# RWKV-7 turn: block-diagonal chunk maps so each state step is one 128-row matmul, with the tail chunk's output product issued earlier

A Trainium2 kernel in raw Bass, reviewed for correctness before it was run.

## The reference

~~~python
import math, functools
import jax, jax.numpy as jnp
from jax import lax
import numpy as np
D_MODEL = 2048
BATCH = 1
SEQ = 512
DEPTH = 1
DEC_BATCH = 8
DEC_SEQ = 4
PAST_LEN = 4096
PAGE_SIZE = 128
N_META = 16
NORM_EPS = 1e-6
A_WIDTH = D_MODEL
A_HEAD = 64
A_HEADS = A_WIDTH // A_HEAD
DECAY_LORA = max(32, int(round(1.8 * D_MODEL ** 0.5 / 32)) * 32)
AAA_LORA = max(32, int(round(1.8 * D_MODEL ** 0.5 / 32)) * 32)
LNX_EPS = 64e-5
B_HEADS = 4
B_KDIM = D_MODEL // 2
B_VDIM = D_MODEL
B_HK = B_KDIM // B_HEADS
B_HV = B_VDIM // B_HEADS
GATE_LORA = 16
GATE_TAU = 16.0
CHUNK = 64
SHIFT_COLS = 3 * A_WIDTH + DECAY_LORA + AAA_LORA
SHIFT_SPLITS = (A_WIDTH, 2 * A_WIDTH, 3 * A_WIDTH, 3 * A_WIDTH + DECAY_LORA)
REST_SIZES = (A_WIDTH, B_KDIM, B_KDIM, B_VDIM, GATE_LORA, B_VDIM, D_MODEL, D_MODEL)
REST_SPLITS = tuple(int(i) for i in np.cumsum(REST_SIZES)[:-1])
N_COLS = SHIFT_COLS + sum(REST_SIZES)
kernel_name = "hybrid_rwkv7_gla_gated_decoder_step"
def _rms_norm(x, g):
    xf = x.astype(jnp.float32)
    y = xf * lax.rsqrt(jnp.mean(xf * xf, axis=-1, keepdims=True) + NORM_EPS)
    return (y * g.astype(jnp.float32)).astype(x.dtype)
def _rwkv7_branch(zs, za, state, buf, mu, w0, w2, a0, a2, k_k, k_a, r_k, lnx_w, lnx_b):
    n, t, _ = zs.shape
    f32 = jnp.float32
    zf = zs.astype(f32)
    prev = jnp.concatenate([buf[:, None, :].astype(f32), zf[:, :-1]], axis=1)
    xs = zf + (prev - zf) * mu.astype(f32)
    r, k, v, w_lo, a_lo = jnp.split(xs, SHIFT_SPLITS, axis=-1)
    w = -jax.nn.softplus(-(w0 + jnp.tanh(w_lo) @ w2)) - 0.5
    decay = jnp.exp(-jnp.exp(w))
    a = jax.nn.sigmoid(a0 + a_lo @ a2)
    hd = lambda u: u.reshape(n, t, A_HEADS, A_HEAD)
    kk = hd(k * k_k)
    kk = kk / jnp.maximum(jnp.sqrt(jnp.sum(kk * kk, axis=-1, keepdims=True)), 1e-12)
    k = k * (1.0 + (a - 1.0) * k_a)
    r, k, v, decay, a = hd(r), hd(k), hd(v), hd(decay), hd(a)
    a_vec = -kk
    b_vec = kk * a
    def step(S, inp):
        r_t, w_t, k_t, v_t, a_t, b_t = inp
        sa = jnp.einsum('nhvk,nhk->nhv', S, a_t)
        S = S * w_t[:, :, None, :] + sa[..., None] * b_t[:, :, None, :] + v_t[..., None] * k_t[:, :, None, :]
        return S, jnp.einsum('nhvk,nhk->nhv', S, r_t)
    seq = tuple(jnp.swapaxes(u, 0, 1) for u in (r, decay, k, v, a_vec, b_vec))
    s_fin, y = lax.scan(step, state.astype(f32), seq)
    y = jnp.swapaxes(y, 0, 1)
    mean = jnp.mean(y, axis=-1, keepdims=True)
    var = jnp.mean(jnp.square(y - mean), axis=-1, keepdims=True)
    y = ((y - mean) * lax.rsqrt(var + LNX_EPS)).reshape(n, t, A_WIDTH) * lnx_w + lnx_b
    bonus = jnp.sum(r * k * r_k.astype(f32), axis=-1, keepdims=True) * v
    y = (y + bonus.reshape(n, t, A_WIDTH)) * jax.nn.silu(za.astype(f32))
    return y.astype(zs.dtype), s_fin, zs[:, -1]
def _gla_branch(q, k, v, g_lo, zb, state, gk_w2, gk_b, norm_w, front):
    n, t, _ = q.shape
    f32 = jnp.float32
    g = jax.nn.log_sigmoid(g_lo.astype(f32) @ gk_w2 + gk_b) / GATE_TAU
    q = q.astype(f32) * (B_HK ** -0.5)
    total = front + t
    c = min(CHUNK, total)
    n_chunks = -(-total // c)
    back = n_chunks * c - total
    def prep(u, d):
        u = jnp.pad(u.astype(f32), ((0, 0), (front, back), (0, 0)))
        return u.reshape(n, n_chunks, c, B_HEADS, d).transpose(1, 0, 3, 2, 4)
    mask = jnp.tril(jnp.ones((c, c), dtype=bool))[:, :, None]
    def step(S, inp):
        qc, kc, vc, gc = inp
        b = jnp.cumsum(gc, axis=2)
        o = jnp.einsum('nhtk,nhkv->nhtv', qc * jnp.exp(b), S)
        diff = b[:, :, :, None, :] - b[:, :, None, :, :]
        dec = jnp.exp(jnp.where(mask, diff, -jnp.inf))
        att = jnp.einsum('nhtk,nhsk,nhtsk->nhts', qc, kc, dec)
        o = o + jnp.einsum('nhts,nhsv->nhtv', att, vc)
        b_last = b[:, :, -1:, :]
        S = S * jnp.exp(b_last)[:, :, 0, :, None] + jnp.einsum('nhsk,nhsv->nhkv', kc * jnp.exp(b_last - b), vc)
        return S, o
    s_fin, o = lax.scan(step, state.astype(f32), (prep(q, B_HK), prep(k, B_HK), prep(v, B_HV), prep(g, B_HK)))
    o = o.transpose(1, 0, 3, 2, 4).reshape(n, n_chunks * c, B_HEADS, B_HV)[:, front:front + t]
    o = o * lax.rsqrt(jnp.mean(o * o, axis=-1, keepdims=True) + NORM_EPS) * norm_w.astype(f32)
    o = o.reshape(n, t, B_VDIM) * jax.nn.silu(zb.astype(f32))
    return o.astype(zb.dtype), s_fin
def _trunk(x, st_rwkv, st_shift, st_gla, gla_front, params):
    (norm_pre, w_in, rwkv_mu, rwkv_w0, rwkv_w2, rwkv_a0, rwkv_a2, rwkv_k_k, rwkv_k_a, rwkv_r_k,
     rwkv_lnx_w, rwkv_lnx_b, gla_gk_w2, gla_gk_b, gla_norm_w, w_out, norm_post) = params
    new_r, new_s, new_g = [], [], []
    for l in range(DEPTH):
        h = _rms_norm(x, norm_pre[l])
        z = h @ w_in[l]
        zs = z[..., :SHIFT_COLS]
        za, qb, kb, vb, glo, zb, ga, gb = jnp.split(z[..., SHIFT_COLS:], REST_SPLITS, axis=-1)
        oa, sr, ss = _rwkv7_branch(zs, za, st_rwkv[l], st_shift[l], rwkv_mu[l], rwkv_w0[l], rwkv_w2[l],
                                   rwkv_a0[l], rwkv_a2[l], rwkv_k_k[l], rwkv_k_a[l], rwkv_r_k[l],
                                   rwkv_lnx_w[l], rwkv_lnx_b[l])
        ob, sg = _gla_branch(qb, kb, vb, glo, zb, st_gla[l], gla_gk_w2[l], gla_gk_b[l], gla_norm_w[l], gla_front)
        m = jax.nn.sigmoid(ga) * oa + jax.nn.sigmoid(gb) * ob
        x = x + _rms_norm(m @ w_out[l], norm_post[l])
        new_r.append(sr.astype(x.dtype))
        new_s.append(ss.astype(x.dtype))
        new_g.append(sg.astype(x.dtype))
    return x, jnp.stack(new_r), jnp.stack(new_s), jnp.stack(new_g)
def setup_inputs(seed: int = 0) -> dict:
    key = jax.random.key(seed)
    ks = jax.random.split(key, 24)
    nrm = lambda k, s, sc: jax.random.normal(k, s, jnp.float32) * sc
    D = D_MODEL
    return {
        "x_prompt": nrm(ks[0], (BATCH, SEQ, D), 1.0),
        "x_sample": nrm(ks[1], (DEC_BATCH, DEC_SEQ, D), 1.0),
        "state_rwkv": nrm(ks[2], (DEPTH, DEC_BATCH, A_HEADS, A_HEAD, A_HEAD), 0.5),
        "state_shift": nrm(ks[3], (DEPTH, DEC_BATCH, SHIFT_COLS), 1.0),
        "state_gla": nrm(ks[4], (DEPTH, DEC_BATCH, B_HEADS, B_HK, B_HV), 1.0),
        "meta_tokens": nrm(ks[5], (N_META, D), 1.0),
        "norm_pre": 1.0 + nrm(ks[6], (DEPTH, D), 0.05),
        "w_in": nrm(ks[7], (DEPTH, D, N_COLS), D ** -0.5),
        "rwkv_mu": jax.random.uniform(ks[8], (DEPTH, SHIFT_COLS), jnp.float32, 0.0, 1.0),
        "rwkv_w0": jax.random.uniform(ks[9], (DEPTH, A_WIDTH), jnp.float32, -6.0, 0.0),
        "rwkv_w2": nrm(ks[10], (DEPTH, DECAY_LORA, A_WIDTH), DECAY_LORA ** -0.5),
        "rwkv_a0": nrm(ks[11], (DEPTH, A_WIDTH), 0.1),
        "rwkv_a2": nrm(ks[12], (DEPTH, AAA_LORA, A_WIDTH), AAA_LORA ** -0.5),
        "rwkv_k_k": 0.85 + nrm(ks[13], (DEPTH, A_WIDTH), 0.05),
        "rwkv_k_a": 1.0 + nrm(ks[14], (DEPTH, A_WIDTH), 0.05),
        "rwkv_r_k": nrm(ks[15], (DEPTH, A_HEADS, A_HEAD), 0.1),
        "rwkv_lnx_w": 1.0 + nrm(ks[16], (DEPTH, A_WIDTH), 0.05),
        "rwkv_lnx_b": nrm(ks[17], (DEPTH, A_WIDTH), 0.01),
        "gla_gk_w2": nrm(ks[18], (DEPTH, GATE_LORA, B_KDIM), GATE_LORA ** -0.5),
        "gla_gk_b": nrm(ks[19], (DEPTH, B_KDIM), 0.1),
        "gla_norm_w": 1.0 + nrm(ks[20], (DEPTH, B_HV), 0.05),
        "w_out": nrm(ks[21], (DEPTH, D, D), D ** -0.5),
        "norm_post": 1.0 + nrm(ks[22], (DEPTH, D), 0.05),
    }
def reference(x_prompt, x_sample, state_rwkv, state_shift, state_gla, meta_tokens, norm_pre, w_in, rwkv_mu,
              rwkv_w0, rwkv_w2, rwkv_a0, rwkv_a2, rwkv_k_k, rwkv_k_a, rwkv_r_k, rwkv_lnx_w, rwkv_lnx_b,
              gla_gk_w2, gla_gk_b, gla_norm_w, w_out, norm_post):
    params = (norm_pre, w_in, rwkv_mu, rwkv_w0, rwkv_w2, rwkv_a0, rwkv_a2, rwkv_k_k, rwkv_k_a, rwkv_r_k,
              rwkv_lnx_w, rwkv_lnx_b, gla_gk_w2, gla_gk_b, gla_norm_w, w_out, norm_post)
    dt = x_prompt.dtype
    meta = jnp.broadcast_to(meta_tokens.astype(dt)[None], (x_prompt.shape[0], N_META, D_MODEL))
    xp = jnp.concatenate([meta, x_prompt], axis=1)
    bp = x_prompt.shape[0]
    z_rwkv = jnp.zeros((DEPTH, bp, A_HEADS, A_HEAD, A_HEAD), dt)
    z_shift = jnp.zeros((DEPTH, bp, SHIFT_COLS), dt)
    z_gla = jnp.zeros((DEPTH, bp, B_HEADS, B_HK, B_HV), dt)
    hp, p_rwkv, p_shift, p_gla = _trunk(xp, z_rwkv, z_shift, z_gla, CHUNK - N_META, params)
    y_prompt = hp[:, N_META:]
    y_sample, s_rwkv, s_shift, s_gla = _trunk(x_sample, state_rwkv, state_shift, state_gla, 0, params)
    return (y_prompt, y_sample, p_rwkv, p_shift, p_gla, s_rwkv, s_shift, s_gla)
_drawn_inputs = setup_inputs
def setup_inputs(seed=0):
    import zlib
    import numpy as np
    out = dict(_drawn_inputs(seed))
    spreads = {}
    factors = {'rwkv_lnx_b': 8.0}
    for name, (base, spread) in spreads.items():
        noise = np.random.default_rng([zlib.crc32(name.encode()), seed]).standard_normal(out[name].shape)
        drawn = base * np.exp(spread * noise) if base else spread * noise
        out[name] = __import__('jax').numpy.asarray(drawn.astype(out[name].dtype))
    for name, factor in factors.items():
        out[name] = (out[name] * factor).astype(out[name].dtype)
    return out
~~~

## The kernel before

This version passed the check below.

Parts that the change does not touch are left out, as marked.

~~~python
from contextlib import ExitStack
from itertools import chain
import numpy as np
import concourse.bass as bass
from concourse import mybir
F32 = mybir.dt.float32
F32R = mybir.dt.float32r
I32 = mybir.dt.int32
ACT = mybir.ActivationFunctionType
ALU = mybir.AluOpType
MUL, ADD, SUB, MIN, MAX = ALU.mult, ALU.add, ALU.subtract, ALU.min, ALU.max
ds = bass.ds
P = 128
D = 2048
KT = D // P
META, SEQ, NSEQ, TS = 16, 512, 8, 4
TP = META + SEQ
T = TP + NSEQ * TS
TOK = T - META
HALF = T // 2
C = 64
NC = 9
NF = 8
TAIL = TP - NF * C
NPAIRS = NSEQ // 2
LAST = T - NF * C
GC = 128
GF = 4
GN = GF + 1
HEAD, LORA, GLORA = 64, 96, 16
SHIFT = 3 * D + 2 * LORA
NPAIR = D // P
BH, BK_, BV = 4, 256, 512
COL_ZA = SHIFT
COL_Q = COL_ZA + D
COL_K = COL_Q + D // 2
COL_V = COL_K + D // 2
COL_GLO = COL_V + D
COL_ZB = COL_GLO + GLORA
COL_GA = COL_ZB + D
COL_GB = COL_GA + D
ZW = 1 + TP + NSEQ * (TS + 1)
DV, DS, DG = 55, 10, 5
DED = 2
DCV, DCS, DCG = 66, 24, 3
DECAY = -0.5 * float(np.exp(-0.5))
class Signal:
    def __init__(self, ctx, nc, name, per=0):
        self.sem, self.name, self.per = ctx.enter_context(nc.semaphore(name)), name, per
        self.count = self.bias = 0
    def next(self, i):
        self.count += 1
        return self.at(i, self.count)
    def at(self, i, k):
        assert k + self.bias > 0, self.name
        return i * self.per + (k + self.bias)
    def close(self):
        assert self.count == self.per, (self.name, self.count)
def seqs(ap):
    return ap[:, TP:T].rearrange("p (s t) -> p s t", s=NSEQ)
def build(nc, x_prompt, x_sample, state_rwkv, state_shift, state_gla, meta_tokens, norm_pre, w_in, rwkv_mu, rwkv_w0,
          rwkv_w2, rwkv_a0, rwkv_a2, rwkv_k_k, rwkv_k_a, rwkv_r_k, rwkv_lnx_w, rwkv_lnx_b, gla_gk_w2, gla_gk_b,
          gla_norm_w, w_out, norm_post, y_prompt, y_sample, p_rwkv, p_shift, p_gla, s_rwkv, s_shift, s_gla):
    ctx = ExitStack()
    with ctx:
        def sb(name, shape, dt=F32):
            return ctx.enter_context(nc.sbuf_tensor(name, shape, dt))
        def sig(name, per=0):
            return Signal(ctx, nc, name, per)
        psum = ctx.enter_context(nc.psum_tensor("psum", [P, 8, 512], F32))
# ... lines 71 to 87 left out
        ARENA = (212863 - 71680 - 8192 - 32768 - 1024 - 768 - 192 - 1600 - 1800 - 4480 - 2240 - 16 - 512) // 4
        arena = sb("arena", [P, ARENA])
        ob_dram = nc.dram_tensor("ob_dram", [NPAIR, P, T], F32, kind="Internal").ap()
        m_dram = nc.dram_tensor("m_dram", [NPAIR, P, T], F32, kind="Internal").ap()
# ... lines 92 to 105 left out
        GK_B, NORM_W, MU_LO = 160, 168, 172
        def bc(ap, n, axis=1):
            u = ap.unsqueeze(axis)
            shape = list(u.shape)
# ... lines 110 to 255 left out
        LEVELS = (1, 2, 4, 8, 16, 32, 64, 128)
        MAIN = NF * C
        LAST_HEAD = BH - 1
        SEQ_BANKS = ((4, 5), (7, 3))
# ... lines 260 to 268 left out
        TILES = (D, 0, 2 * D, COL_ZA, COL_GA, COL_GB)
# ... lines 270 to 307 left out
        with nc.Block() as block:
            @block.sync
            def _(sp):
                def low_rank(t, cols):
                    for half in range(2):
                        sp.wait_ge(pb.lo.sem, pb.lo.at(0, 2 * t - 1 + half))
                        for n, col in enumerate(cols):
                            width, rows = (GLORA if n else LORA), slice(half * D // 2, (half + 1) * D // 2)
                            sp.dma_start(raw[half][:, :, n * LORA:n * LORA + width],
                                         w_in[0, rows, col:col + width].rearrange("(k p) c -> p k c", p=P)).then_inc(pb.loaded[half].sem, 16)
                sp.sem_inc(pb.lo.sem, 2)
                for t in range(5):
# ... lines 320 to 326 left out
                    else:
                        sp.dma_start(x[0:TAIL, :], x_prompt[0, SEQ - TAIL:SEQ, :]).then_inc(load_x[t].sem, 16)
                        sp.dma_start(x[TAIL:LAST, :], x_sample.rearrange("s t d -> (s t) d")).then_inc(load_x[t].sem, 16)
                    if t == 2:
                        low_rank(0, (3 * D, COL_GLO))
# ... lines 332 to 351 left out
            def _(pool):
# ... lines 353 to 467 left out
                pool.sem_inc(stored.sem, 1)
                def head_of(i, last=False):
                    restart()
                    mine = g_order
# ... lines 472 to 496 left out
                    for s in range(NSEQ):
# ... lines 498 to 501 left out
                        if s in (1, 3):
                            for before in (s - 1, s):
                                pool.wait_ge(store_s8[before].sem, store_s8[before].at(i, 16))
                                pool.sem_inc(waited.sem, 1)
                                load_state(before + 4)
# ... lines 507 to 522 left out
            def _(act):
# ... lines 524 to 569 left out
                def evacuate(i, t, half):
# ... lines 571 to 580 left out
                    act.wait_ge(pc.evacuated.sem, pc.evacuated.next(i))
                def gate_bias(i, mine, head, n):
                    gk_x.count = 2 * head + n
                    act.wait_ge(gk_done.sem, gk_done.at(i, 2 * head + n + 1))
                    for half in range(2):
                        act.sem_inc(waited.sem, 1)
                        signal = gk_x if half else mine
                        activation(b_g[n][:, half * HALF:(half + 1) * HALF], bank[6 - 2 * n + half][:, 0:HALF], ACT.Identity,
                                   bias=params[:, ds(2 * i + (GK_B + 2 * head + n), 1)]).then_inc(signal.sem, 1)
                        act.wait_ge(signal.sem, signal.next(i))
                def gate_logs(i, mine, head):
                    for n in range(2):
                        act.wait_ge(gk_abs.sem, gk_abs.at(i, 2 * head + n + 1))
                        activation(qk[n], qk[n], ACT.Exp, scale=-1.0).then_inc(mine.sem, 1)
                        act.wait_ge(mine.sem, mine.next(i))
# ... lines 596 to 612 left out
                act.wait_ge(masks.sem, masks.count)
                def head_of(i, last=False):
                    restart()
                    mine = s_order
# ... lines 617 to 730 left out
                    act.wait_ge(o_done.sem, o_done.at(i, GN))
                    copy(o_all[:, :, MAIN:T], bank[2][:, 0:4 * LAST].rearrange("p (n t) -> p n t", n=4)).then_inc(o_read.sem, 1)
                    act.wait_ge(o_read.sem, o_read.next(i))
                    activation(sq_tail[:, 0:4 * LAST].rearrange("p (n t) -> p n t", n=4), o_all[:, :, MAIN:T], ACT.Square).then_inc(tail_squared.sem, 1)
                    act.wait_ge(tail_squared.sem, tail_squared.next(i))
                    if not last:
# ... lines 737 to 744 left out
                    act.wait_ge(tail_summed.sem, tail_summed.at(i, 1))
                    activation(rs_tail, bank[3][:, 0:LAST], ACT.Sqrt, scale=16.0 / BV, bias=tiny[:, 3:4]).then_inc(tail_root.sem, 1)
                    act.wait_ge(tail_root.sem, tail_root.next(i))
                    if not last:
# ... lines 749 to 754 left out
            def _(dve):
# ... lines 756 to 811 left out
                pc.split_lo(dve, i, mine, 1)
                def gate_abs(i, head, n):
                    gk_abs.count = 2 * head + n
                    dve.wait_ge(gk_x.sem, gk_x.at(i, 2 * head + n + 1))
                    stt(out=qk[n], in0=b_g[n], scalar=-1.0, in1=b_g[n], op0=MUL, op1=MAX).then_inc(gk_abs.sem, 1)
                    dve.wait_ge(gk_abs.sem, gk_abs.next(i))
                def gate_scan(i, mine, head, n):
                    dve.wait_ge(gk_ln.sem, gk_ln.at(i, 2 * head + n + 1))
                    stt(out=exp_[n], in0=b_g[n], scalar=0.0, in1=qk[n], op0=MIN, op1=SUB).then_inc(mine.sem, 1)
                    dve.wait_ge(mine.sem, mine.next(i))
# ... lines 822 to 833 left out
                def head_of(i, last=False):
                    restart()
                    mine = v_order
                    def take(level):
# ... lines 838 to 841 left out
                        signal = mine if w else level_taken
                        dve.copy_predicated(att[:, 0:GF, :], bc(m, GF).bitcast(I32), bank[2].rearrange("p (c t) -> p c t", c=GF)).then_inc(signal.sem, 1)
                        dve.wait_ge(signal.sem, signal.next(i))
                        if w:
# ... lines 846 to 848 left out
                    def diff(level):
                        L = LEVELS[level]
# ... lines 851 to 855 left out
                    def factors(level):
                        L = LEVELS[level]
                        for n in range(2):
                            dve.wait_ge(level_exp.sem, level_exp.at(i, 2 * level + n - 1))
                            for h, x in enumerate((k_g[n], q_g[n])):
                                signal = level_ready if n and h else mine
                                tt(blocks(qk[n], L)[:, :, h, :], blocks(exp_[n], L)[:, :, h, :], blocks(x, L)[:, :, h, :], MUL).then_inc(signal.sem, 1)
                                dve.wait_ge(signal.sem, signal.next(i))
                    def rows(n):
                        dve.wait_ge(v_turned.sem, v_turned.at(i, n + 1))
                        for b in range(2):
# ... lines 867 to 1018 left out
                    dve.wait_ge(mine.sem, mine.next(i))
                    tt(gz_tail, gz_tail, bc(rs_tail, 4), MUL).then_inc(mine.sem, 1)
                    dve.wait_ge(mine.sem, mine.next(i))
                    tt(gz_tail, gz_tail, params[:, NORM_W:NORM_W + 4].unsqueeze(2).to_broadcast([P, 4, LAST]), MUL).then_inc(mine.sem, 1)
                    dve.wait_ge(mine.sem, mine.next(i))
                    tt(o_all[:, :, MAIN:T], o_all[:, :, MAIN:T], gz_tail, MUL).then_inc(merged.sem, 1)
# ... lines 1025 to 1031 left out
            def _(pe):
# ... lines 1033 to 1066 left out
                pe.wait_ge(pb.evacuated.sem, pb.evacuated.at(0, 2))
                def gate_logits(i, head, n):
                    if n == 0:
                        pe.wait_ge(load_gk.sem, load_gk.at(i, 16 * head + 16))
                        pe.sem_inc(waited.sem, 1)
                        if head:
# ... lines 1073 to 1097 left out
                def head_of(i, last=False):
# ... lines 1099 to 1102 left out
                    def gram_level(level):
                        L = LEVELS[level]
# ... lines 1105 to 1272 left out
            @block.vector
            def _(dve):
                for s in own_signals[2::4]:
                    dve.sem_clear(s.sem)
            @block.sync
            def _(sp):
                for s in own_signals[3::4]:
                    sp.sem_clear(s.sem)
        scope.close()
        ar = Arena()
        ar.at = 2 * ZW
        v_pad = ar(C + NC * C)
        early = ar.at
        k_t, r_t, cum, a_t, kk_t, exc, sq, e_t, lw = (ar(T) for _ in range(9))
        middle = ar.at
        ar.at = early
        n_d, t_d, x2, t2, t_full, inv = (ar(NC, C) for _ in range(6))
        af = ar(NC, P)
        assert ar.at <= middle
        ar.at = early
        p_t = ar(2, NC, C)
        m_t, n_t = ar(NC, C), ar(NC, C)
        assert ar.at <= early + 4 * NC * C
        ar.at = middle
        bonus, gate, y_t, tg, ob = (ar(T) for _ in range(5))
        a_r, b_k = ar(NC, P), ar(NC, P)
        gram = ar(NC, 2, P)
        state8_in = gram[:, 0:4].rearrange("p c h t -> p (c h t)").rearrange("p (s k) -> p s k", s=NSEQ)
        slots = gram.rearrange("p c h t -> p (c h) t")
        uv = ar(NC, P)
        causal = ar(2, P)
        lower = ar(2, C)
        block16 = ar(C)
        eye2 = ar(C)
        member = ar(9)
        states = ar(NC, C)
        uv_tail = ar(P)
        s8, s8_new = ar(NSEQ, C), ar(NSEQ, C)
        a8 = ar(640)
        uv8 = [ar(NSEQ, C) for _ in range(2)]
        decays = ar(NC + NSEQ)
        a8g = a8[:, 0:NC * C].rearrange("p (g t) -> p g t", g=NC)
        state_out = ar(NC, P)
        assert ar.at <= lora_first
        v_order, s_order, g_order = sig("d_vector", DV), sig("d_scalar", DS), sig("d_pool", DG)
        s_first, v_first, g_first = sig("d_scalar_first"), sig("d_vector_first"), sig("d_pool_first")
        seeded, shifted, saved = sig("d_seeded", 3), sig("d_shifted", 3), sig("d_saved", 3)
        low_done, low_read = sig("d_low_done", 2), sig("d_low_read", 2)
        k_squared, square_sum, key_norm = sig("d_k_squared", 1), sig("d_square_sum", 1), sig("d_key_norm", 1)
        cum_ready, exps = sig("d_cum", 1), sig("d_exps", 3)
        rk_ready, rk_sum, bonus_done = sig("d_rk", 1), sig("d_rk_sum", 1), sig("d_bonus", 1)
        products, tanh_gate = sig("d_products", 1), sig("d_tanh_gate", 2)
        decays_ready, a8_ready = sig("d_decays", 1), sig("d_a8", 1)
        gram_done, gram_read, v_turned, v_read = sig("d_gram_done", 3), sig("d_gram_read", 3), sig("d_v_turned", 3), sig("d_v_read", 3)
        bk_turned, bk8_read, bk_read = sig("d_bk_turned", 1), sig("d_bk8_read", 1), sig("d_bk_read", 1)
        s8_turned, s8_ready = sig("d_s8_turned", 1), sig("d_s8_ready", 1)
        inv_mm, inv_a, inv_b, inv_ready = sig("d_inverse_products", 10), sig("d_inverse_scalar", 5), sig("d_inverse_vector", 9), sig("d_inverse_start", 1)
        t_done, a_rows_done, from_v_done = sig("d_t_done", 1), sig("d_a_rows_done", 1), sig("d_from_v_done", 1)
        af_read, af_ready = sig("d_af_read", 2), sig("d_af_ready", 1)
        pq_done, p_ready, q_ready, tail_ready = sig("d_pq_done", 1), sig("d_p_ready", 1), sig("d_q_ready", 1), sig("d_uv_tail", 1)
        map_done, gain_done, map_ready, gain_ready, r_ready = sig("d_map_done", 1), sig("d_gain_done", 1), sig("d_map", 1), sig("d_gain", 1), sig("d_r_seen", 1)
        y_state, y_ready, s_done, s_ready = sig("d_y_state", 1), sig("d_y_ready", 1), sig("d_s_done", NF), sig("d_s_ready", NF)
        uv8_ready = sig("d_uv8", 2)
        s8_done, s8_next = sig("d_s8_done", 1), sig("d_s8_next", 1)
        mean_done, centred, squared, var_done, root = sig("d_mean_done", 1), sig("d_centred", 1), sig("d_squared", 1), sig("d_var_done", 1), sig("d_root", 1)
# ... lines 1338 to 1346 left out
        M_EARLY = 4
# ... lines 1348 to 1372 left out
        LAST_TURN = NPAIR - 1
        CROSSED = 4
        CHUNK_ORDER = (4, 0, 5, 1, 6, 2, 7, 3, 8)
# ... lines 1376 to 1378 left out
        MERGE_AT = 4
# ... lines 1380 to 1385 left out
        with nc.Block() as block:
# ... lines 1387 to 1397 left out
            def _(pool):
                def seed(eng, i, mine, t):
                    seeded.count = t if t < 6 else t - 3
                    first = (16, 0, 32)[t % 6] + t // 6
                    pool.tensor_copy(shift_buffers(z_[t % 2])[:, :, 0],
                                     shift_in[:, 0:384].rearrange("p (s j) -> p s j", j=48)[:, :, ds(i + first, 1)].rearrange(
                                         "p s j -> p (s j)")).then_inc(seeded.sem, 1)
                    eng.wait_ge(seeded.sem, seeded.next(i))
                def open_turn(i, mine, t):
                    save(pool, i, mine, t)
                    save(pool, i, mine, t + 1)
                    pool.wait_ge(shifted.sem, shifted.at(i, 1 + t // 2))
                    pool.sem_inc(waited.sem, 1)
                    seed(pool, i, mine, t + 2)
                def load_lora(at):
                    for n, w in enumerate((rwkv_w2, rwkv_a2)):
                        pool.dma_start(lora_w[n][0:LORA, :], w[0, :, at]).then_inc(load_low.sem, 16)
                pool.sem_inc(stored.sem, 1)
                mine, i = g_first, 0
                for t in range(2):
                    pool.memset(z_[t][:, 0:1], 0.0).then_inc(mine.sem, 1)
                    pool.wait_ge(mine.sem, mine.next(i))
                    seed(pool, i, mine, t)
                mine = masks
                for tile in (a_r[:, NF, :], b_k[:, NF, :], v_pad, a8):
                    pool.memset(tile, 0.0).then_inc(mine.sem, 1)
                    pool.wait_ge(mine.sem, mine.next(i))
                open_turn(i, g_first, 0)
                pool.memset(causal, 1.0).then_inc(mine.sem, 1)
                pool.wait_ge(mine.sem, mine.next(i))
                for half in range(2):
                    rows = slice(64 * half, 64 * half + 64)
                    for n in range(2):
                        m = causal[rows, n, :].rearrange("p (a t) -> p a t", a=2)
                        pool.affine_select(out=m, in_=m, compare_op=ALU.is_ge, fill=0.0, base=-1, pattern=[[1, 2], [1, C]],
                                           channel_multiplier=-1).then_inc(mine.sem, 1)
                        pool.wait_ge(mine.sem, mine.next(i))
                    for a in range(2):
                        m = causal[rows, 1, a * C:a * C + TAIL]
                        pool.affine_select(out=m, in_=m, compare_op=ALU.is_ge, fill=0.0, base=TAIL - 1, pattern=[[0, TAIL]],
                                           channel_multiplier=-1).then_inc(mine.sem, 1)
                        pool.wait_ge(mine.sem, mine.next(i))
                        m = causal[rows, 1, a * C + TAIL:(a + 1) * C].rearrange("p (g u) -> p g u", u=TS)
                        pool.affine_select(out=m, in_=m, compare_op=ALU.is_ge, fill=0.0, base=-TAIL,
                                           pattern=[[-TS, 12], [0, TS]], channel_multiplier=1).then_inc(mine.sem, 1)
                        pool.wait_ge(mine.sem, mine.next(i))
# ... lines 1444 to 1446 left out
                pool.wait_ge(mine.sem, mine.next(i))
                pool.memset(eye2, 0.0).then_inc(mine.sem, 1)
                pool.wait_ge(mine.sem, mine.next(i))
                pool.memset(member, 1.0).then_inc(mine.sem, 1)
                pool.wait_ge(mine.sem, mine.next(i))
                for half in range(2):
# ... lines 1453 to 1487 left out
                    pool.wait_ge(mine.sem, mine.next(i))
                def turn_of(i, last=False):
                    recount()
                    mine = g_order
# ... lines 1492 to 1517 left out
                    pool.tensor_copy(a8[:, C + TAIL:C + TAIL + (C + TS) * NSEQ].rearrange("p (s x) -> p s x", x=C + TS)[:, :, 0:TS],
                                     a_r[:, NF, TAIL:TAIL + NSEQ * TS].rearrange("p (s t) -> p s t", s=NSEQ)).then_inc(a8_ready.sem, 1)
                    pool.wait_ge(a8_ready.sem, a8_ready.next(i))
                    pool.sem_inc(waited.sem, 1)
# ... lines 1522 to 1544 left out
            def _(act):
                act.sem_inc(out_read.sem, 1)
                def evacuate(eng, i, mine, t):
# ... lines 1548 to 1552 left out
                    to_shift_buffer(eng, i, mine, pd, t, z_[t % 2])
                def turn_of(i, last=False):
                    recount()
                    mine = s_order
# ... lines 1557 to 1603 left out
                    for g in range(3):
                        act.wait_ge(v_turned.sem, v_turned.at(i, g + 1))
                        cs, src = (slice(4 * g, 4 * g + 4), bank[4 + g]) if g < 2 else (slice(NF, NC), bank[3][:, P:2 * P])
                        if g == 2:
                            act.wait_ge(gram_read.sem, gram_read.at(i, 3))
                        nc.scalar.copy(uv[C:P, cs, :], src[C:P].rearrange("p (c k) -> p c k", k=P)).then_inc(v_read.sem, 1)
                        act.wait_ge(v_read.sem, v_read.next(i))
                    pd.split_hi(act, i, mine, 5)
# ... lines 1612 to 1639 left out
                    act.wait_ge(mine.sem, mine.next(i))
                    nc.scalar.copy(uv[0:C, :, 0:C], pq[:, :, C:P]).then_inc(p_ready.sem, 1)
                    act.wait_ge(p_ready.sem, p_ready.next(i))
                    tanh_gate_of(5, pd.evacuated)
# ... lines 1644 to 1646 left out
                    act.wait_ge(mine.sem, mine.next(i))
                    nc.scalar.copy(y_t[:, NF * C:T], bank[6][:, C:C + LAST]).then_inc(y_ready.sem, 1)
                    act.wait_ge(y_ready.sem, y_ready.next(i))
                    if last:
# ... lines 1651 to 1683 left out
            def _(dve):
# ... lines 1685 to 1691 left out
                def turn_of(i, last=False):
# ... lines 1693 to 1730 left out
                    for part, (x, e, out, sign) in enumerate(((kk_t, exc, a_r, -1.0), (r_t, e_t, a_r, 1.0), (a_t, cum, b_k, 1.0), (k_t, cum, b_k, 1.0))):
# ... lines 1732 to 1734 left out
                        signal = products if part == 3 else mine
                        stt(out=out[:, NF, o:o + LAST], in0=x[:, NF * C:T], scalar=sign, in1=e[:, NF * C:T], op0=MUL, op1=MUL).then_inc(signal.sem, 1)
                        dve.wait_ge(signal.sem, signal.next(i))
                    dve.wait_ge(rk_sum.sem, rk_sum.at(i, 1))
# ... lines 1739 to 1750 left out
                    for g in range(3):
                        dve.wait_ge(gram_done.sem, gram_done.at(i, g + 1))
                        cs, first, n = ((slice(0, 4), 2, 4), (slice(4, 8), 6, 4), (slice(NF, NC), 2, 1))[g]
                        for h in range(2):
                            signal = gram_read if h else mine
                            tt(gram[:, cs, h, :], bank[first + h][:, 0:n * P].rearrange("p (c t) -> p c t", c=n), bc(causal[:, g // 2, :], n), MUL).then_inc(signal.sem, 1)
                            dve.wait_ge(signal.sem, signal.next(i))
                    dve.wait_ge(decays_ready.sem, decays_ready.at(i, 1))
                    dve.wait_ge(t_done.sem, t_done.at(i, 1))
                    tt(t_full[:, 0:NF, :], pair(6, 0, NF).rearrange("p (c t) -> p c t", c=NF), bc(lower[:, 0, :], NF), MUL).then_inc(mine.sem, 1)
                    dve.wait_ge(mine.sem, mine.next(i))
                    tt(t_full[:, NF, :], pair(6, NF, 1), lower[:, 1, :], MUL).then_inc(mine.sem, 1)
                    dve.wait_ge(mine.sem, mine.next(i))
                    tt(t_d, t_full, bc(block16, NC), MUL).then_inc(mine.sem, 1)
                    dve.wait_ge(mine.sem, mine.next(i))
                    for h in range(2):
                        for cs, at in ((slice(0, CROSSED), 64 - 64 * h), (slice(CROSSED, NC), 64 * h)):
                            tt(n_d[at:at + 64, cs], gram[0:64, cs, h, 0:C], bc(block16[0:64], cs.stop - cs.start), MUL).then_inc(mine.sem, 1)
                            dve.wait_ge(mine.sem, mine.next(i))
                    for h in range(2):
                        tt(inv[64 * h:64 * h + 64, 0:CROSSED], gram[0:64, 0:CROSSED, h, 0:C], bc(block16[0:64], CROSSED), MUL).then_inc(mine.sem, 1)
                        dve.wait_ge(mine.sem, mine.next(i))
                    tt(inv[:, 0:CROSSED], inv[:, 0:CROSSED], bc(eye2, CROSSED), ADD).then_inc(mine.sem, 1)
                    dve.wait_ge(mine.sem, mine.next(i))
                    tt(inv[:, CROSSED:NC], n_d[:, CROSSED:NC], bc(eye2, NC - CROSSED), ADD).then_inc(inv_ready.sem, 1)
                    dve.wait_ge(inv_ready.sem, inv_ready.next(i))
                    dve.wait_ge(af_read.sem, af_read.at(i, 2))
                    tt(af[:, NF, C:P], af[:, NF, C:P], bank[5][:, 5 * C:6 * C], ADD).then_inc(af_ready.sem, 1)
                    dve.wait_ge(af_ready.sem, af_ready.next(i))
                    tt(t_full, t_full, bc(eye2, NC), SUB).then_inc(mine.sem, 1)
                    dve.wait_ge(mine.sem, mine.next(i))
                    def both(op, signal):
# ... lines 1783 to 1802 left out
                        cols = slice(half * HALF, (half + 1) * HALF)
                        stt(out=gate[:, cols], in0=tg[:, cols], scalar=1.0, in1=gate[:, cols], op0=ADD, op1=MUL).then_inc(mine.sem, 1)
                        dve.wait_ge(mine.sem, mine.next(i))
                    for n in range(2):
                        dve.wait_ge(inv_mm.sem, inv_mm.at(i, 7 + 2 * n))
                        both(lambda c, b: tt(t2[:, c, :], b(6), bc(eye2, NC), ADD), inv_b)
                        if not last:
                            pd.split_lo(dve, i, mine, 6, halves=(n,))
                        dve.wait_ge(inv_mm.sem, inv_mm.at(i, 8 + 2 * n))
                        both(lambda c, b: tt(inv[:, c, :], inv[:, c, :], b(2), ADD), inv_b)
                    dve.wait_ge(pq_done.sem, pq_done.at(i, 1))
                    pq = psum[0:C, 5:8, :].rearrange("p b (s x) -> p (b s) x", x=P)[:, 0:NC]
                    dve.tensor_copy(p_t[0:C, 1], pq[:, :, 0:C]).then_inc(mine.sem, 1)
                    dve.wait_ge(mine.sem, mine.next(i))
                    dve.tensor_copy(uv[0:C, :, C:P], pq[:, :, C:P]).then_inc(q_ready.sem, 1)
                    dve.wait_ge(q_ready.sem, q_ready.next(i))
                    dve.wait_ge(p_ready.sem, p_ready.at(i, 1))
                    ts(uv_tail, uv[:, NF, :], member[:, 0:1], None, MUL).then_inc(tail_ready.sem, 1)
                    dve.wait_ge(tail_ready.sem, tail_ready.next(i))
                    dve.wait_ge(map_done.sem, map_done.at(i, 1))
                    maps = psum[:, 2:5, :].rearrange("p b (s x) -> p (b s) x", x=P)[:, 0:NC]
                    tt(m_t, maps[:, :, 0:C], bc(eye2, NC), ADD).then_inc(map_ready.sem, 1)
                    dve.wait_ge(map_ready.sem, map_ready.next(i))
                    dve.wait_ge(gain_done.sem, gain_done.at(i, 1))
                    tt(n_t, psum[:, 5:7, :].rearrange("p b x -> p (b x)")[:, 0:NC * C].rearrange("p (c t) -> p c t", c=NC),
                       decays[:, 0:NC].unsqueeze(2).to_broadcast([P, NC, C]), MUL).then_inc(gain_ready.sem, 1)
                    dve.wait_ge(gain_ready.sem, gain_ready.next(i))
                    tt(a_r[:, :, C:P], a_r[:, :, C:P], maps[:, :, C:P], ADD).then_inc(r_ready.sem, 1)
                    dve.wait_ge(r_ready.sem, r_ready.next(i))
                    dve.wait_ge(load_ob.sem, load_ob.at(i, 16))
                    def merge_gate(half):
                        dve.wait_ge(pd.evacuated.sem, pd.evacuated.at(i, 11 + half))
                        cols = slice(half * HALF, (half + 1) * HALF)
                        stt(out=ob[:, cols], in0=tg[:, cols], scalar=1.0, in1=ob[:, cols], op0=ADD, op1=MUL).then_inc(mine.sem, 1)
                        dve.wait_ge(mine.sem, mine.next(i))
                    merge_gate(0)
                    for c in range(1, NC):
                        dve.wait_ge(s_done.sem, s_done.at(i, c))
                        stt(out=states[:, c, :], in0=bank[2][:, 0:C], scalar=decays[:, c:c + 1], in1=n_t[:, c, :], op0=MUL, op1=ADD).then_inc(s_ready.sem, 1)
                        dve.wait_ge(s_ready.sem, s_ready.next(i))
                        if c == MERGE_AT:
                            merge_gate(1)
                    for h in range(2):
                        tt(uv8[h], bc(uv[:, NF, 64 * h:64 * h + 64], NSEQ), member[:, 1:].unsqueeze(2).to_broadcast([P, NSEQ, C]), MUL).then_inc(uv8_ready.sem, 1)
                        dve.wait_ge(uv8_ready.sem, uv8_ready.next(i))
                    dve.wait_ge(s8_done.sem, s8_done.at(i, 1))
# ... lines 1849 to 1886 left out
            def _(pe):
                def turn_of(i, last=False):
# ... lines 1889 to 1942 left out
                    def half_of(c, h, crossed):
                        return head[1 - h if crossed and c < CROSSED else h]
                    def each(b, left, right, signal=None, crossed=(1, 1), keep=False):
                        for c in CHUNK_ORDER:
                            for identity in ((False, True) if keep and c < CROSSED else (False,)):
# ... lines 1948 to 2050 left out
                    run(5)
                    pe.wait_ge(p_ready.sem, p_ready.at(i, 1))
                    pe.sem_inc(waited.sem, 1)
                    pe.wait_ge(q_ready.sem, q_ready.at(i, 1))
                    pe.sem_inc(waited.sem, 1)
                    for c in range(NC):
                        k = C if c < NF else TAIL
                        for h in range(2):
                            m = mm(bank[2 + c // 4][head[h], c % 4 * P:(c % 4 + 1) * P], p_t[0:k, h, c, :], gram[0:k, c, h, :], start=True, stop=True)
                    m.then_inc(map_done.sem, 1)
                    pe.wait_ge(tail_ready.sem, tail_ready.at(i, 1))
                    pe.sem_inc(waited.sem, 1)
                    for c in range(NC):
                        for h in range(2):
                            right = uv[:, c, 64 * h:64 * h + 64] if c < NF else uv_tail[:, 64 * h:64 * h + 64]
                            m = mm(bank[5 + c // NF][head[h], c % NF * C:(c % NF + 1) * C], gram[:, c, h, 0:C], right, start=True, stop=True)
                    m.then_inc(gain_done.sem, 1)
                    for c in range(NF):
                        for h in range(2):
                            mm(bank[7][head[h], c * C:(c + 1) * C], uv[:, c, 64 * h:64 * h + 64], gram[:, c, h, C:P], start=(c == 0), stop=False,
                               skip_group_check=True)
                    run(4)
                    for c in range(1, NC):
                        if c == 1:
                            pe.wait_ge(map_ready.sem, map_ready.at(i, 1))
                            pe.sem_inc(waited.sem, 1)
                            pe.wait_ge(gain_ready.sem, gain_ready.at(i, 1))
                            pe.sem_inc(waited.sem, 1)
                            for h in range(2):
                                mm(bank[6][head[h], C:C + LAST], uv[:, NF, 64 * h:64 * h + 64], gram[:, NF, h, C:C + LAST], start=True, stop=False,
                                   skip_group_check=True)
                            pe.wait_ge(r_ready.sem, r_ready.at(i, 1))
                            pe.sem_inc(waited.sem, 1)
                        else:
                            pe.wait_ge(s_ready.sem, s_ready.at(i, c - 1))
                            pe.sem_inc(waited.sem, 1)
                        for h in range(2):
                            before = n_t[head[h], 0, :] if c == 1 else states[head[h], c - 1, :]
                            m = mm(bank[2][head[h], 0:C], m_t[head[h], c, :], before, start=True, stop=True)
                        m.then_inc(s_done.sem, 1)
                        run(2)
                    for c in range(1, NF):
                        for h in range(2):
                            before = n_t[head[h], 0, :] if c == 1 else states[head[h], c - 1, :]
                            mm(bank[7][head[h], c * C:(c + 1) * C], before, a_r[head[h], c, C:P], start=False, stop=True, skip_group_check=True)
                    for h in range(2):
                        mm(bank[6][head[h], C:C + TAIL], states[head[h], NF - 1, :], a_r[head[h], NF, C:C + TAIL], start=False, stop=False,
                           skip_group_check=True)
                    for s in range(NSEQ):
                        at = TAIL + s * TS
                        for h in range(2):
                            m = mm(bank[6][head[h], C + at:C + at + TS], s8[head[h], s, :], a_r[head[h], NF, C + at:C + at + TS], start=False,
                                   stop=(s == NSEQ - 1), skip_group_check=True)
                    m.then_inc(y_state.sem, 1)
                    run(4)
                    for h in range(2):
                        pe.wait_ge(uv8_ready.sem, uv8_ready.at(i, h + 1))
                        pe.sem_inc(waited.sem, 1)
                        m = mm(bank[3][head[h], :], gram[:, NF, h, 0:C], uv8[h], start=True, stop=True)
                    m.then_inc(s8_done.sem, 1)
                    run(10)
# ... lines 2112 to 2152 left out
        TURNS = NPAIR // 2
        token_rows = [(t, P if t < 4 else NSEQ * TS) for t in range(5)]
        with nc.Block() as block:
# ... lines 2156 to 2170 left out
            def _(pool):
# ... lines 2172 to 2175 left out
                rows = shift_rows.rearrange("j (s c) -> j s c", s=9)
                pool.dma_start(p_shift[0, 0, 0:3 * D].rearrange("(j c) -> j c", c=P), rows[:, 0, :]).then_inc(store_shift.sem, 16)
                for s in range(NSEQ):
                    pool.dma_start(s_shift[0, s, 0:3 * D].rearrange("(j c) -> j c", c=P), rows[:, 1 + s, :]).then_inc(store_shift.sem, 16)
                for j in range(2):
                    cols = slice(3 * D + j * LORA, 3 * D + (j + 1) * LORA)
# ... lines 2182 to 2233 left out
            def _(dve):
# ... lines 2235 to 2240 left out
                def take(g, part):
# ... lines 2242 to 2246 left out
                    dve.tensor_tensor(o_rows[:, rows, col], bank[b][:, 0:2 * P].rearrange("p (a c) -> p a c", a=2),
                                      bc(norm_row[:, col], 2), MUL).then_inc(signal.sem, 1)
                    dve.wait_ge(signal.sem, signal.next(0))
                    if part:
# ... lines 2251 to 2310 left out
def kernel(**inputs):
# ... lines 2312 to 2318 left out
    aps = {name: nc.dram_tensor(f"in_{name}_dram", value.shape, F32, kind="ExternalInput").ap() for name, value in data.items()}
    aps |= {name: nc.dram_tensor(f"out_{name}_dram", shape, F32, kind="ExternalOutput").ap() for name, shape in shapes.items()}
# ... lines 2321 to 2326 left out
~~~

## The change

The serial chain over chunk states is shortened on the tensor engine. The two heads' 64x64 chunk maps are stored as one 128x128 block-diagonal tile per chunk, zeroed once and refilled on the diagonal each turn, so one matmul replaces two per step. The tail chunk's value-times-gram product, which needs neither maps nor gains, is issued before the chain with the other output products, filling time that was spent waiting for the vector engine.

~~~diff
--- before.py
+++ after.py
@@ -39,9 +39,9 @@
 COL_ZB = COL_GLO + GLORA
 COL_GA = COL_ZB + D
 COL_GB = COL_GA + D
 ZW = 1 + TP + NSEQ * (TS + 1)
-DV, DS, DG = 55, 10, 5
+DV, DS, DG = 56, 10, 5
 DED = 2
 DCV, DCS, DCG = 66, 24, 3
 DECAY = -0.5 * float(np.exp(-0.5))
 class Signal:
@@ -1290,9 +1290,9 @@
         af = ar(NC, P)
         assert ar.at <= middle
         ar.at = early
         p_t = ar(2, NC, C)
-        m_t, n_t = ar(NC, C), ar(NC, C)
+        n_t = ar(NC, C)
         assert ar.at <= early + 4 * NC * C
         ar.at = middle
         bonus, gate, y_t, tg, ob = (ar(T) for _ in range(5))
         a_r, b_k = ar(NC, P), ar(NC, P)
@@ -1312,8 +1312,9 @@
         uv8 = [ar(NSEQ, C) for _ in range(2)]
         decays = ar(NC + NSEQ)
         a8g = a8[:, 0:NC * C].rearrange("p (g t) -> p g t", g=NC)
         state_out = ar(NC, P)
+        m_t = ar(NF, P)
         assert ar.at <= lora_first
         v_order, s_order, g_order = sig("d_vector", DV), sig("d_scalar", DS), sig("d_pool", DG)
         s_first, v_first, g_first = sig("d_scalar_first"), sig("d_vector_first"), sig("d_pool_first")
         seeded, shifted, saved = sig("d_seeded", 3), sig("d_shifted", 3), sig("d_saved", 3)
@@ -1418,9 +1419,9 @@
                     pool.memset(z_[t][:, 0:1], 0.0).then_inc(mine.sem, 1)
                     pool.wait_ge(mine.sem, mine.next(i))
                     seed(pool, i, mine, t)
                 mine = masks
-                for tile in (a_r[:, NF, :], b_k[:, NF, :], v_pad, a8):
+                for tile in (a_r[:, NF, :], b_k[:, NF, :], v_pad, a8, m_t):
                     pool.memset(tile, 0.0).then_inc(mine.sem, 1)
                     pool.wait_ge(mine.sem, mine.next(i))
                 open_turn(i, g_first, 0)
                 pool.memset(causal, 1.0).then_inc(mine.sem, 1)
@@ -1820,10 +1821,12 @@
                     ts(uv_tail, uv[:, NF, :], member[:, 0:1], None, MUL).then_inc(tail_ready.sem, 1)
                     dve.wait_ge(tail_ready.sem, tail_ready.next(i))
                     dve.wait_ge(map_done.sem, map_done.at(i, 1))
                     maps = psum[:, 2:5, :].rearrange("p b (s x) -> p (b s) x", x=P)[:, 0:NC]
-                    tt(m_t, maps[:, :, 0:C], bc(eye2, NC), ADD).then_inc(map_ready.sem, 1)
-                    dve.wait_ge(map_ready.sem, map_ready.next(i))
+                    for h in range(2):
+                        rows, signal = slice(64 * h, 64 * h + 64), map_ready if h else mine
+                        tt(m_t[rows, :, 64 * h:64 * h + 64], maps[rows, 1:NC, 0:C], bc(eye2[rows], NF), ADD).then_inc(signal.sem, 1)
+                        dve.wait_ge(signal.sem, signal.next(i))
                     dve.wait_ge(gain_done.sem, gain_done.at(i, 1))
                     tt(n_t, psum[:, 5:7, :].rearrange("p b x -> p (b x)")[:, 0:NC * C].rearrange("p (c t) -> p c t", c=NC),
                        decays[:, 0:NC].unsqueeze(2).to_broadcast([P, NC, C]), MUL).then_inc(gain_ready.sem, 1)
                     dve.wait_ge(gain_ready.sem, gain_ready.next(i))
@@ -2068,27 +2071,25 @@
                     for c in range(NF):
                         for h in range(2):
                             mm(bank[7][head[h], c * C:(c + 1) * C], uv[:, c, 64 * h:64 * h + 64], gram[:, c, h, C:P], start=(c == 0), stop=False,
                                skip_group_check=True)
+                    for h in range(2):
+                        mm(bank[6][head[h], C:C + LAST], uv[:, NF, 64 * h:64 * h + 64], gram[:, NF, h, C:C + LAST], start=True, stop=False,
+                           skip_group_check=True)
                     run(4)
                     for c in range(1, NC):
                         if c == 1:
                             pe.wait_ge(map_ready.sem, map_ready.at(i, 1))
                             pe.sem_inc(waited.sem, 1)
                             pe.wait_ge(gain_ready.sem, gain_ready.at(i, 1))
                             pe.sem_inc(waited.sem, 1)
-                            for h in range(2):
-                                mm(bank[6][head[h], C:C + LAST], uv[:, NF, 64 * h:64 * h + 64], gram[:, NF, h, C:C + LAST], start=True, stop=False,
-                                   skip_group_check=True)
                             pe.wait_ge(r_ready.sem, r_ready.at(i, 1))
                             pe.sem_inc(waited.sem, 1)
                         else:
                             pe.wait_ge(s_ready.sem, s_ready.at(i, c - 1))
                             pe.sem_inc(waited.sem, 1)
-                        for h in range(2):
-                            before = n_t[head[h], 0, :] if c == 1 else states[head[h], c - 1, :]
-                            m = mm(bank[2][head[h], 0:C], m_t[head[h], c, :], before, start=True, stop=True)
-                        m.then_inc(s_done.sem, 1)
+                        before = n_t[:, 0, :] if c == 1 else states[:, c - 1, :]
+                        mm(bank[2][:, 0:C], m_t[:, c - 1, :], before, start=True, stop=True).then_inc(s_done.sem, 1)
                         run(2)
                     for c in range(1, NF):
                         for h in range(2):
                             before = n_t[head[h], 0, :] if c == 1 else states[head[h], c - 1, :]
~~~

## The check

The check is the build for the chip, then a run in the instruction-level simulator with its race detector on. The run must end, and the outputs must be finite and agree with the reference within bounds. The ways it can end:

A. it passes
B. a data race: two accesses to the same memory (SBUF, PSUM or DRAM) that nothing orders, a PSUM bank conflict among them
C. a semaphore race: a wait that different increments can meet, or an increment or clear that is not ordered with a wait and can change what the wait sees
D. deadlock or hang: instructions wait on each other for ever, whether the build finds the cycle, the simulator stops, or the run times out
E. NaN or inf turns up in an output or on the way
F. wrong values: finite, but they differ from the reference by more than the check allows
G. a read of memory that was never written or still holds another tile's data, or an access out of bounds
H. the build refuses the kernel: no space, an operand or instruction that the hardware rules do not allow, or a check of the builder such as low-precision accumulation
I. the chip stops the program with an error

## The review, before the run

**Block-diagonal map.** `m_t = ar(NF, P)` is zeroed once under `masks`. Each turn writes rows 64h to 64h+63 and columns 64h to 64h+63 from `maps[rows, 1:NC, 0:C]` plus `eye2[rows]`. That is eight maps, and chunk c uses index c-1 for c = 1..8. With `m_t` stationary and `before` as the full 128 rows of `n_t[:, 0, :]` or `states[:, c - 1, :]`, each head contracts only with its own block. Nothing shown writes the off-diagonal zeros again. Layout and values are right.

**Semaphores.** The h = 0 write increments `mine`, which is one more per turn and matches `DV` 55 to 56. The h = 1 write increments `map_ready`, still once per turn. DVE waits after each write, so `map_ready` covers both halves. `s_done` still rises once per c, giving NF = 8. PE's `waited` increments are unchanged. The pool memset adds one to `masks`, whose uses follow `masks.count`.

**Space.** `ARENA` comes to 21897 words. The phase's buffers reach 20460 after `state_out`, and `m_t` adds 1024, giving 21484. `lora_first` is not shown. If only two 128-word LoRA tiles sit above it, the assertion holds.

**Bank 2 in the chain.** PE still waits for `map_ready`, `gain_ready` and `r_ready` before its first write, and for `s_ready` before each later one. All DVE reads of banks 2 to 4 through `maps` are therefore over. Safe.

**Bank 6 and the moved products.** This place deserves the least trust.
- The gain loop writes `bank[5 + c // NF]`. For c = 8 that is bank 6, columns 0:64, and `gain_done` follows.
- DVE waits for `gain_done` and forms `n_t` from `psum[:, 5:7, :]`, 9*64 = 576 columns. That is all of bank 5 and columns 0:64 of bank 6, on all 128 partitions. Only then does `gain_ready` rise.
- Formerly PE wrote `bank[6][head[h], C:C + LAST]` after `pe.wait_ge(gain_ready.sem, gain_ready.at(i, 1))`. Now it issues those two matmuls right after the bank 7 products.
- Between the `gain_done` increment and these writes PE has no wait at all. DVE's bank 6 read and PE's bank 6 write are both released by the same gain loop, and nothing orders one against the other.

The columns are disjoint (0:64 against 64:112), so the bytes do not overlap. `start=True` clears accumulate bits only, so the gain data survives. Bank and partitions are the same, however. The Trainium skill's PSUM page says two engines on one bank and quadrant collide even at different columns, and tells authors to guard by bank. Sixteen bank 7 matmuls come first, but that is only elapsed time. DVE must also finish two 512-element map additions before it starts `n_t`.

The kernel elsewhere respects the bank rule. ACT reads `bank[3][:, P:2 * P]` only after `gram_read.at(i, 3)`, although DVE reads just columns 0:P of that bank. The `r_ready` wait before bank 2 is reused also makes sense by bank: DVE's last map read covers columns C:P of each block, while PE overwrites 0:C. The bank 7 products needed no such wait, because gains occupy only banks 5 and 6. The old position of the bank 6 products after `gain_ready` was the guard, and the move removes it.

**Earlier readers of bank 6.** The `pq` reads of banks 5 to 7 by DVE are closed by `q_ready` before the map matmuls. Safe.

**Numerics and initialisation.** The added terms are exact zeros. `states` and `n_t` are written on all partitions before use. `tail_ready` was waited for before the gains, and the moved product reads only `uv` and `gram`, both already complete.

The remaining doubt is whether the detector judges PSUM by bank or by byte, and the unseen `lora_first`.

A 16%, B 73%, C 1%, D 1%, E 1%, F 2%, G 1%, H 4%, I 1%.

Forecast: B

## The result

The version failed with a data race.

~~~text
PsumBankConflict: PSUM bank conflict (core 0): DVE READ(psum) and the earlier PE WRITE(psum) both use PSUM bank 6, partitions 0-31, and nothing orders them: the earlier instruction is PE instruction #6767 and engine DVE is only synchronized with PE instructions through #6750. Two engines may not access one 2048-byte PSUM bank within the same 32-partition quadrant at the same time, reads included and whether or not their bytes overlap (here partitions 0-63 on PE and 0-127 on DVE): the bank is one single-ported RAM per partition and the hardware does not arbitrate. On trn2 the NEFF runs to completion and NRT reports TRAINIUM_NC_ERROR_TYPE_PSUM_COLLISION (NRT_EXEC_COMPLETED_WITH_ERR, code 1004), a colliding read can return corrupted data and a colliding Activation or DVE write is mostly dropped; measured for every pairing of a PE write, an Activation read or write and a DVE read or write in one block, clean across quadrants and across banks. Order the two with a semaphore wait, or put them on different banks. (neuron-cc's scheduler fences such pairs, in a pass concourse does not run; Tile serializes the accesses to each PSUM bank.)
Prior Instruction I-17589 :  PE Matmult out=[dt.float32@psum_set+3136:[[4096, 64], [1, 48]]] in=[dt.float32@arena_set+14034:[[21897, 128], [1, 48]], dt.float32@arena_set+15250:[[21897, 128], [1, 64]]] start_tensor_calc=True stop_tensor_calc=False tile_size=(128, 64) tile_position=(0, 0) 
Current Instruction I-12541 : DVE TensorTensor wait:S[d_gain_done]>=1 out=[dt.float32@arena_set+2930:[[21897, 128], [1, 576]]] in=[dt.float32@psum_set+2560:[[4096, 128], [1, 576]], dt.float32@arena_set+19291:[[21897, 128], [1, 9], [0, 64]]] op=AluOpType.mult  update:S[d_gain]++1
~~~

## The repair

A later version passed the same check. Against the failing version:

~~~diff
--- before.py
+++ after.py
@@ -2066,21 +2066,18 @@
                     for c in range(NC):
                         for h in range(2):
                             right = uv[:, c, 64 * h:64 * h + 64] if c < NF else uv_tail[:, 64 * h:64 * h + 64]
                             m = mm(bank[5 + c // NF][head[h], c % NF * C:(c % NF + 1) * C], gram[:, c, h, 0:C], right, start=True, stop=True)
                     m.then_inc(gain_done.sem, 1)
                     for c in range(NF):
                         for h in range(2):
                             mm(bank[7][head[h], c * C:(c + 1) * C], uv[:, c, 64 * h:64 * h + 64], gram[:, c, h, C:P], start=(c == 0), stop=False,
                                skip_group_check=True)
-                    for h in range(2):
-                        mm(bank[6][head[h], C:C + LAST], uv[:, NF, 64 * h:64 * h + 64], gram[:, NF, h, C:C + LAST], start=True, stop=False,
-                           skip_group_check=True)
                     run(4)
                     for c in range(1, NC):
                         if c == 1:
                             pe.wait_ge(map_ready.sem, map_ready.at(i, 1))
                             pe.sem_inc(waited.sem, 1)
                             pe.wait_ge(gain_ready.sem, gain_ready.at(i, 1))
                             pe.sem_inc(waited.sem, 1)
                             pe.wait_ge(r_ready.sem, r_ready.at(i, 1))
                             pe.sem_inc(waited.sem, 1)
@@ -2088,18 +2085,21 @@
                             pe.wait_ge(s_ready.sem, s_ready.at(i, c - 1))
                             pe.sem_inc(waited.sem, 1)
                         before = n_t[:, 0, :] if c == 1 else states[:, c - 1, :]
                         mm(bank[2][:, 0:C], m_t[:, c - 1, :], before, start=True, stop=True).then_inc(s_done.sem, 1)
                         run(2)
                     for c in range(1, NF):
                         for h in range(2):
                             before = n_t[head[h], 0, :] if c == 1 else states[head[h], c - 1, :]
                             mm(bank[7][head[h], c * C:(c + 1) * C], before, a_r[head[h], c, C:P], start=False, stop=True, skip_group_check=True)
+                    for h in range(2):
+                        mm(bank[6][head[h], C:C + LAST], uv[:, NF, 64 * h:64 * h + 64], gram[:, NF, h, C:C + LAST], start=True, stop=False,
+                           skip_group_check=True)
                     for h in range(2):
                         mm(bank[6][head[h], C:C + TAIL], states[head[h], NF - 1, :], a_r[head[h], NF, C:C + TAIL], start=False, stop=False,
                            skip_group_check=True)
                     for s in range(NSEQ):
                         at = TAIL + s * TS
                         for h in range(2):
                             m = mm(bank[6][head[h], C + at:C + at + TS], s8[head[h], s, :], a_r[head[h], NF, C + at:C + at + TS], start=False,
                                    stop=(s == NSEQ - 1), skip_group_check=True)
                     m.then_inc(y_state.sem, 1)
~~~

## Which parts matter

Each of these was run through the same check:

- only the part of the repair at lines 2075 to 2077 (from `for h in range(2):`) of the failing version: gave wrong values ("output 0 (1, 512, 2048): relative error 4.597e-02 (under 2e-2 is asked for); farthest at (0, 509, 432): -1.161136507987976 for 0.6301143765449524 / output 1 (8, 4, 2048): relative error 3.972e-01 (under 2e-2 is asked for); farthest at (4, 3, 159): -0.5871482491493225 for -3.83217191696167 / output 2 (1, 1, 32, 64, 64): relative error 7.783e-06 (under 2e-2 is asked for); farthest at (0, 0, 19, 61, 21): 5.715433120727539 for 5.715575218200684")
- only the part of the repair at lines 2097 to 2097 (from `for h in range(2):`) of the failing version: failed with a data race, as before

## Why

The fault is the new place of these two matmuls, issued for h = 0 and 1 before `run(4)` and before any wait for the vector engine's read:

`mm(bank[6][head[h], C:C + LAST], uv[:, NF, 64 * h:64 * h + 64], gram[:, NF, h, C:C + LAST], start=True, stop=False,`

The vector engine may still have that bank to read. The gain loop writes `bank[5 + c // NF]`, so chunks 0 to 7 fill bank 5 and chunk 8 lands in bank 6, columns 0 to 63. `m.then_inc(gain_done.sem, 1)` follows. The vector engine waits for that and forms `n_t` from `psum[:, 5:7, :]`, whose first `NC*C` = 576 columns are bank 5 and the first 64 columns of bank 6.

The message decodes to exactly these two instructions:
- The PE output at `psum_set+3136` is 6*512 + 64, so bank 6 from column 64. It has 48 columns, which is `LAST` = 560 - 512, on 64 partitions. This is the h = 0 product.
- The DVE input at `psum_set+2560` is 5*512, with 576 columns on 128 partitions. It carries `wait:S[d_gain_done]>=1` and `update:S[d_gain]++1`, so it is the `n_t` multiply of the first turn.
- The vector engine is synchronised with PE through #6750, and the conflicting write is #6767. That distance of 17 fits the last gain matmul, then NF*2 = 16 bank 7 matmuls, then the first bank 6 matmul.

In code order PE signals `gain_done`, issues the bank 7 products and then the bank 6 products without a wait. The vector engine's read is released by `gain_done` too. No edge runs from that read back to PE until `pe.wait_ge(gain_ready.sem, gain_ready.at(i, 1))`, which now stands after the writes. The columns (0:64 and 64:112) are disjoint, but the rule is per bank and quadrant.

The repair removes the early pair and issues the same pair after the chain and the bank 7 state products. By then PE has passed the `gain_ready` wait, which the `n_t` multiply raises on completion, so its read of bank 6 is over. The pair still comes before the `start=False` products into the same columns. This is a cure: a real wait now separates read and write.

Both parts are needed, as the runs show:
- Adding the later pair alone leaves the early one, and the race stays.
- Removing the early pair alone clears the race but gives wrong values. Output 0 is off by 4.597e-02 and output 1 by 3.972e-01, while output 2 agrees to 7.783e-06. The tail chunk's output loses its value product and also the `start=True` that opens its accumulation, while the state path does not use that product. The farthest point of output 0, row 509, is token 525 with the 16 meta tokens, which lies in the tail chunk. The printed errors alone do not separate the missing term from stale accumulation.

The block-diagonal `m_t`, its memset, `DV` = 56 and the single matmul per step remain in the passing version, so none of them is a fault by itself. Returning the pair to its old place just after the `gain_ready` wait should also work with the new `m_t` (not run).

## On a chip

It could do harm: the Trainium skill's PSUM page reports that a TensorE write overlapping a VectorE read in one bank and quadrant raises `PSUM_COLLISION` (status 1004) even at disjoint columns, and that the reader mostly gets wrong data, which here could corrupt `n_t`. Whether the two would meet in time on a chip was not run; nothing in the failing code forbids it.

## The review in hindsight

The review was right, and in the right place. The deciding step was to list the banks of the `n_t` read from its 576 columns, find that they run into bank 6, and then ask what PE waits for between `m.then_inc(gain_done.sem, 1)` and the moved product. It found no wait and saw that the old position after `gain_ready` had been the guard.

It refused to count the sixteen bank 7 matmuls as ordering. The message bears this out: the conflicting write is 17 PE instructions past the last one the vector engine had synchronised with.

Its stated doubt, whether the detector judges by bank or by byte, is settled by the text "whether or not their bytes overlap". Its other doubt, the limit `lora_first`, is settled because the build got through to the simulator. No real flaw shows in the argument.

## What to carry to other kernels

When a matmul is moved ahead of a wait, list every PSUM bank it writes and find the last read or write of that bank by each other engine. The wait it left may have been the only thing ordering the two. Compute a reader's banks from its full column count, because a view over several banks can spill a few columns into one that seems free. Disjoint columns do not help; look for a semaphore wait that follows the other engine's last access, or for a different bank or quadrant.
